# A change to a kernel

A Trainium2 kernel in raw Bass. Each change is traced through the code before it is run; then its result is given, and at the end why.

## The inputs

From the reference program:

~~~python
D_MODEL = 1024
BATCH = 1
SEQ = 256
DEPTH = 1
HEAD_DIM = 64
ROPE_DIM = HEAD_DIM // 4
ROPE_THETA = 500000.0
Q_BLOCK = 128
EPS = 1e-6
NEG_INF = -1e30
FORCED_SCORE = 1e6
NSA_HEADS = 8
NSA_KV_HEADS = 2
NSA_GROUP = NSA_HEADS // NSA_KV_HEADS
CMP_LEN = 32
CMP_STRIDE = 16
CMP_HIDDEN = 128
SLC_BLOCK = 64
SLC_TOPN = 8
WINDOW = 512
DSA_HEADS = 8
KV_LORA = 128
NOPE_DIM = HEAD_DIM - ROPE_DIM
IDX_HEADS = 8
IDX_DIM = 64
IDX_TOPK_MAX = 256
D_FF = ((8 * D_MODEL + 3 * 256 - 1) // (3 * 256)) * 256
IN_SPLITS = (NSA_HEADS * HEAD_DIM,) + (NSA_KV_HEADS * HEAD_DIM,) * 6 + (
    3 * NSA_HEADS, DSA_HEADS * HEAD_DIM, KV_LORA, ROPE_DIM, IDX_HEADS * IDX_DIM, IDX_DIM, IDX_HEADS)
IN_WIDTH = sum(IN_SPLITS)
GRID_W = 64
CTX_LEN = 256
CHUNK = 64
GLA_HEADS = 4
GLA_DK = 64
GLA_DV = 128
GLA_GATE_RANK = 16
GLA_GATE_TAU = 16.0
RET_HEADS = 4
RET_DK = 128
RET_DV = 128
RET_GAMMA_EXP0 = 5
ROPE_BASE = 10000.0
N_EXPERTS = 16
EC_CAPACITY_FACTOR = 2
EXPERT_FF = 1408
N_ADA = 6
def setup_inputs(seed=0):
    out = dict(first_inputs(seed))
    for name, value in second_inputs(seed + 1).items():
        if name != "x":
            out[name + "_2"] = value
    return out
def setup_inputs(seed=0):
    import zlib
    import numpy as np
    out = dict(_drawn_inputs(seed))
    spreads = {}
    factors = {'g_post_mix': 2.863,
     'g_post_ffn': 3.322,
     'cmp_pe': 2.953,
     'cmp_b1': 8.0,
     'cmp_b2': 8.0,
     'g_kv_norm': 3.778,
     'norm1_w_2': 5.189,
     'gla_gate_b_2': 5.672,
     'gla_norm_w_2': 8.0,
     'ret_norm_w_2': 8.0,
     'norm2_w_2': 5.898}
    for name, (base, spread) in spreads.items():
        noise = np.random.default_rng([zlib.crc32(name.encode()), seed]).standard_normal(out[name].shape)
        drawn = base * np.exp(spread * noise) if base else spread * noise
        out[name] = jnp.asarray(drawn.astype(out[name].dtype))
    for name, factor in factors.items():
        out[name] = (out[name] * factor).astype(out[name].dtype)
    return out
~~~

## The kernel

This version passes the check below. Parts that the changes do not touch are left out, as marked.

~~~python
import math
import numpy as np
import concourse.bass as bass
from concourse import mybir
from contextlib import ExitStack
F32 = mybir.dt.float32
U32 = mybir.dt.uint32
R32 = mybir.dt.float32r
ALU = mybir.AluOpType
ACT = mybir.ActivationFunctionType
AX = mybir.AxisListType
SLOT = 2048
# ... lines 13 to 110 left out
    tt = np.stack([p, p + 128], axis=1)
# ... lines 112 to 116 left out
        at, parts = 0, []
# ... lines 118 to 135 left out
ROWS = [("c1r", 1024), ("c2r", 1024), ("fin", 1024), ("b2v", 64), ("gnorm", 1024), ("gateb", 512), ("rlog", 8), ("posr", 512)]
# ... lines 137 to 148 left out
    def sig(self, name, *index):
        engine, lane, *event = name.split()
        key = f"{engine}_{lane}"
        if key not in self.sems:
            self.sems[key] = self.make(f"s_{key}")
        n = self.count[key] = self.count.get(key, 0) + 1
        if event:
            if self.dry:
                assert (name, *index) not in self.value, (name, index)
                self.value[(name, *index)] = n
            assert self.value[(name, *index)] == n, (name, index)
        self.latest[engine] = (self.sems[key], n)
        return self.sems[key], 1
    def at(self, name, *index):
        if self.dry:
            return None, 0
        engine, lane, _ = name.split()
        return self.sems[f"{engine}_{lane}"], self.value[(name, *index)]
# ... lines 167 to 171 left out
    def wait_ge(self, s, v):
        if s is not None and self.met.get(id(s), 0) < v:
            self.met[id(s)] = v
            self.e.wait_ge(s, v)
class Dry:
    def then_inc(self, s, n):
        return self
    def wait_ge(self, s, v):
        pass
# ... lines 181 to 188 left out
def build(nc, D, out, coff):
    ctx = ExitStack()
    with ctx:
# ... lines 192 to 196 left out
        sig, at, prev = book.sig, book.at, book.prev
# ... lines 198 to 200 left out
        X = sb("X", 2048)
# ... lines 202 to 207 left out
        arena = sb("arena", ARENA)
        PS = ctx.enter_context(nc.psum_tensor("PS", [128, 8, 512], F32))
        PSF = PS[:, :, :].rearrange("p b n -> p (b n)")
        Xv = X[:, :].rearrange("p (t d) -> p t d", t=2)
# ... lines 212 to 222 left out
        def two(v):
            return v.rearrange("p (t d) -> p t d", t=2)
        mods2, mc2, affs2, lg, gcol = al(2048), al(64), al(48), al(8), al(32)
# ... lines 226 to 233 left out
        prv = two(pr)
# ... lines 235 to 241 left out
        GTv, dupv = two(GT), two(dup)
# ... lines 243 to 252 left out
        Y1v = two(Y1)
# ... lines 254 to 263 left out
        hcv, CXv = hc.rearrange("p (k t) -> p k t", k=8), two(CX)
        pcv, pcr = two(pc[:, 0:1600]), two(pc)
        top[0] = base_c
        Y2, s22, GUH = al(2048), al(8), al(5632)
        Y2v = two(Y2)
# ... lines 269 to 276 left out
        pjv = two(pj)
        OG, OR = pjv[:, :, 512:1024], pjv[:, :, 1568:2080]
        after_pj = top[0]
        HH4 = al(2048)
        SGN = [al(32), al(32)]
        KEf = al(2048)
        Lf, QEf, QS, Ff, XL4 = al(1024), al(1024), al(64), al(16), al(2048)
        assert top[0] <= ARENA - 1536
        GZx, PM1 = mods2[:, 1024:1280], mods2[:, 1024:2048]
        scr = ring[:, KEPT * SLOT:NRAW * SLOT]
        TH, DM, RQT, RKT = scr[:, 0:2048], scr[:, 2048:4096], scr[:, 4096:5120], scr[:, 5120:6144]
        gqT, gkT, EKN, EQ1, EQ2 = scr[:, 6144:6656], scr[:, 6656:7168], scr[:, 7168:8192], scr[:, 8192:9216], scr[:, 9216:10240]
        tmpG, TG = EKN, [EQ1, EQ2]
        KEq = KEf.rearrange("p (c q n) -> p c q n", c=4, q=4)
        SXD, TK = [(1, 2), (0, 3)], EKN[:, 0:512].rearrange("p (c n) -> p c n", c=4)
        GW2, GBr2 = RQT[:, 0:512], RQT[:, 512:1024]
        HH5, HH6 = HH4[:, 0:1024], HH4[:, 1024:2048]
        places[id(HH5)], places[id(HH6)] = (HH5, rnd(HH4)[:, 0:1024]), (HH6, rnd(HH4)[:, 1024:2048])
        NMORE = 4
        top[0] = base2 - nc2
        XE, junkf, SLG, SGT = al(4096), al(2048), al(1024), al(1024)
# ... lines 298 to 304 stand in the diff
        SELr = rnd(mods2)[:, 0:1024]
        def C(name, lo=0, hi=None):
            late, o, w = coff[name]
            return (CT2 if late else CT)[:, o + lo:o + (w if hi is None else hi)]
        def PR(name, lo=0, hi=None):
            o, w = PO[name]
            return PT[:, o + lo:o + (w if hi is None else hi)]
        GWc, GBrc = PR("wuk"), PR("wuv")
        gn = PT[:, PO["wuk"][0]:PO["wuk"][0] + 1024]
        GZW = PR("wz").rearrange("p (k n) -> p k n", k=8)
        ident = C("ident")
        cosA = C("cosA").rearrange("p (t c) -> p t c", t=2).unsqueeze(2)
        sinA = C("sinA").rearrange("p (t c) -> p t c", t=2).unsqueeze(2)
        once = {k: sem(f"s_{k}") for k in ("c1", "x", "consts", "par", "c1r", "c2r", "b2v", "x2",
                                           "ctx", "gw", "rlog", "gateb", "consts2", "gw2", "gateb2", "gnorm", "fin", "posr", "out")}
        def loaded(name):
            return once[name], 16
        def row(name):
# ... lines 323 to 388 left out
        for S in PLAN:
# ... lines 390 to 392 left out
        for (S, i), j in HIGH.items():
# ... lines 394 to 423 left out
        def used(name, i):
# ... lines 425 to 432 left out
            if name == "egu":
                return at("pe moe gu", *i)
            if name == "ed":
                return at("pe moe dn", *i)
# ... lines 437 to 445 left out
        def tensor(e):
# ... lines 447 to 473 left out
            def gate_rows(q, bank):
                w.wait_ge(*loaded("consts"))
                w.wait_ge(*at("v gate col", q))
                for c in range(8):
                    i = mm(PS[:, bank + c // 4, 128 * (c % 4):128 * (c % 4) + 128], gcol[:, 8 * q + c:8 * q + c + 1].broadcast_to([128, 128]), ident, start=True, stop=True)
                i.then_inc(*sig("pe gate row", q))
            def norm(S, junk, banks, free):
                yield
                for k in range(0, 8, 2):
# ... lines 483 to 487 left out
                    for j in (k, k + 1):
                        for t in range(2):
                            i = tr(PS[:, b, 256 * (j % 2) + 128 * t:256 * (j % 2) + 128 * t + 128], two(junk)[:, t, 128 * j:128 * j + 128])
                    i.then_inc(*sig(f"pe {S} tr", k))
                    yield
            def norm_turned(S, junk, banks, free, after):
                for t in range(2):
                    w.wait_ge(*at(f"v {S} x{t}"))
                    for k in range(0, 8, 2):
                        for f in free(k, t):
                            w.wait_ge(*f)
                        for j in (k, k + 1):
                            i = tr(PS[:, banks[k // 2], 256 * (j % 2) + 128 * t:256 * (j % 2) + 128 * t + 128], two(junk)[:, t, 128 * j:128 * j + 128])
# ... lines 501 to 503 left out
            def dense(S, xh, xl, bank, free, tiles=False):
                groups, nk = DENSE[S]
                for n, (g, k0, kk) in enumerate(PLAN[S]):
# ... lines 507 to 509 left out
                    for t in range(2):
# ... lines 511 to 514 left out
                        for k in range(k0, k0 + kk):
                            w.wait_ge(*at(f"v {S} xl", k // 2))
                            c = slice((k - k0) * wc, (k - k0 + 1) * wc)
# ... lines 518 to 575 left out
            def attention(h):
# ... lines 577 to 579 left out
                for kind in ("slc", "win", "dsa"):
                    for t in range(2):
# ... lines 582 to 592 left out
                        for x in range(4):
# ... lines 594 to 601 left out
                            p = mm(PSF[:, o:o + n], qT, kT, start=True, stop=True)
# ... lines 603 to 756 left out
            norm_turned("nf", Y1, (0, 1, 2, 3), lambda k, t: [at("a gate row", 0), at("v out1 ot", 2), at("a out1 ot", 3)], lambda k: None)
# ... lines 758 to 777 left out
            def context():
                yield
                yield from norm("nc", pc, (5, 6, 7), lambda k: [at("v nc h", k - 6) if (k - 6) % 4 else at("a nc h", k - 6)] if k >= 6 else [at("a gate row", 0), at("a nf h", 6)])
# ... lines 781 to 813 left out
                L, KW = two(CX[:, 0:1024]), CX[:, 1024:2048].rearrange("p (d t n) -> p d t n", d=2, t=2)
# ... lines 815 to 862 left out
            gh = [tile(rnd(mods2)), tile(rnd(GUH))]
# ... lines 864 to 870 left out
            norm_turned("n2", junk3, (4, 5, 6, 7), lambda k, t: [at("a gu gt", 10), at("a gate row", 1), at("v ctx sr", 2), at("a ctx sr", 3)], lambda k: None)
            def w_in2():
# ... lines 873 to 876 left out
                for n, _ in enumerate(dense("in2", tile(rnd(HH4)), tile(rnd(XL4)), lambda g, t: 7 if t else 2, free)):
# ... lines 878 to 885 left out
            def gla():
# ... lines 887 to 893 left out
                L = two(Lf)
# ... lines 895 to 936 left out
                w.wait_ge(*at("a gate row", 2))
# ... lines 938 to 947 left out
                for s in range(4):
                    if s < 3:
                        w.wait_ge(*(at("v gla tk", s - 1) if s else at("v gla pm", 1, 1)))
                        for d in range(2):
                            c = 3 - s if d else s
                            z = 64 * (c % 2)
                            for r in range(2):
                                for hh in range(2):
                                    i = mm(PS[64 * hh:64 * hh + 64, d, 128 * r:128 * r + 128], KN[z:z + 64, d, c // 2, 128 * r + 64 * hh:128 * r + 64 * hh + 64],
                                           pjv[z:z + 64, c // 2, 512 + 256 * r + 128 * hh:640 + 256 * r + 128 * hh], start=True, stop=True)
# ... lines 958 to 1049 left out
            norm_turned("nr", junkf, (0, 1, 2, 3), lambda k, t: [at("a gate row", 3)], lambda k: logits(k - 2) if k else None)
# ... lines 1051 to 1083 left out
            for grp in range(4):
                for x, (f0, fw) in enumerate(THIRD):
# ... lines 1086 to 1090 left out
                    if n > 1:
                        w.wait_ge(*at("v moe he", n - 2))
                    for k in range(8):
# ... lines 1094 to 1100 left out
                        i.then_inc(*sig("pe moe gu", grp, x, k))
                    nch = fw // 128
                    w.wait_ge(*at("v moe he", n))
                    if n:
                        w.wait_ge(*at("a moe ht", n - 1))
# ... lines 1106 to 1108 left out
                    i.then_inc(*sig("pe moe ht", n))
                    n += 1
                if grp == 3:
                    w.wait_ge(*at("v moe he", 11))
                    for g3 in range(3):
                        w.wait_ge(*at("v moe ye", g3))
                        w.wait_ge(*at("a moe ye", g3))
                        for t in range(2):
                            for hh in range(2):
                                mm(PS[:, 2 * t + hh, :], SGT[:, 256 * g3 + 128 * t:256 * g3 + 128 * t + 128],
                                   YE[:, 1024 * g3 + 512 * hh:1024 * g3 + 512 * hh + 512], start=g3 == 0, stop=False)
                for c in range(NDOWN):
                    s = slot("ed", (grp, c))
                    w.wait_ge(*s.ready)
                    w.wait_ge(*at("a moe ht", n - 1))
                    if grp:
                        w.wait_ge(*at("v moe ye", grp - 1))
                        w.wait_ge(*at("a moe ye", grp - 1))
                    for hh in range(2):
                        for ee in range(4):
                            o = 1024 * ee + 512 * hh
                            i = mm(PS[32 * ee:32 * ee + 32, 6 + hh, :], HT[:, 128 * c + 32 * ee:128 * c + 32 * ee + 32], s.view[:, o:o + 512],
                                   start=c == 0, stop=c == 10, tile_position=(0, 32 * ee))
                    i.then_inc(*sig("pe moe dn", grp, c))
# ... lines 1133 to 1140 stand in the diff
            def stt(o, a, s, b, o0, o1):
                return e.scalar_tensor_tensor(out=o, in0=a, scalar=s, in1=b, op0=o0, op1=o1)
            def chain():
                w.wait_ge(*prev("v"))
            def silu(name, cols, cact, th):
                ov = cact.rearrange("p (k m) -> p k m", k=8)
                m = 32 // len(cols)
                for n, c in enumerate(cols):
                    t8 = th[:, 8 * n:8 * n + 8]
                    w.wait_ge(*at(f"a {name} th", n))
                    stt(t8, t8, 1.0, PR(c), ALU.add, ALU.mult).then_inc(*sig(f"v {name} th", n))
                    chain()
                    i = ts(ov[:, :, n * m:n * m + m], t8.unsqueeze(2).broadcast_to([128, 8, m]), 0.5, None, ALU.mult)
                    i.then_inc(*sig(*((f"v {name} cact",) if n == len(cols) - 1 else (f"v {name} part", n))))
            def ada(n):
                yield
                w.wait_ge(*at("pe ada out", n))
                w.wait_ge(*loaded("par"))
                for z in range(2):
                    c = 2 * (n - 24) + z
                    i = ts(mc2[:, 2 * c:2 * c + 2], PS[:, 7, 256 + 2 * z:258 + 2 * z], PR("ba2", c, c + 1), None, ALU.add)
                i.then_inc(*sig("v ada out", n))
                yield
            def vads(units):
                for n in units:
# ... lines 1166 to 1169 left out
                    for z in range(2):
# ... lines 1171 to 1177 left out
                        i = e.tensor_tensor_reduce(out=wv, in0=wv, in1=CB[:, 1024 * b:1024 * b + 1024], scale=1.0, scalar=0.0, op0=ALU.mult, op1=ALU.add, accum_out=o)
                        i.then_inc(*sig(*(("v vad use", n) if z else ("v vad",))))
                        yield
            def gate_col(q):
# ... lines 1182 to 1186 left out
                if q < 2:
                    i.then_inc(*sig("v gate"))
                    chain()
                    i = tt(o, o, PR(("gqm", "gqf")[q]), ALU.mult)
                i.then_inc(*sig("v gate col", q))
            def shift_bias(name, mcol, half):
                o = mcol.rearrange("p (n c) -> p n c", c=2)[:, 16 * half:16 * half + 16, 0]
                chain()
                tt(o, o, PR(name, 24 * half, 24 * half + 16), ALU.add).then_inc(*sig("v gate"))
            def silu_row(b):
                cb = CB[:, 1024 * b:1024 * b + 1024]
                w.wait_ge(*at("a cb th", b))
                stt(cb, CBT[:, 1024 * b:1024 * b + 1024], 1.0, cb, ALU.add, ALU.mult).then_inc(*sig("v cb"))
                chain()
                ts(cb, cb, 0.5, None, ALU.mult).then_inc(*sig("v cb set", b))
# ... lines 1202 to 1204 left out
            def affine(S, mcol, base_, which, g, dst):
                mv = mcol.rearrange("p (n c) -> p n c", c=2)
                chain()
                stt(dst[:, 0:8], mv[:, base_ + 8:base_ + 16, which], 1.0, g, ALU.add, ALU.mult)
                cp(dst[:, 8:16], mv[:, base_:base_ + 8, which]).then_inc(*sig(f"v {S} affine"))
            def norm(S, src, junk, st, banks, aff, dst, mine=(2, 6)):
                w.wait_ge(*at(f"g {S} rs"))
                ts(two(junk)[:, 0, :], src[:, 0, :], st[:, 2:3], None, ALU.mult).then_inc(*sig(f"v {S} x0"))
                yield
                for k in range(0, 8, 2):
                    if k in mine:
                        b = banks[k // 2 % len(banks)]
                        w.wait_ge(*at(f"pe {S} tr", k))
                        if aff is None:
                            cp(dst[:, 256 * k:256 * k + 512], PS[:, b, :]).then_inc(*sig(f"v {S} h", k))
                        else:
                            for j in (k, k + 1):
                                i = ts(dst[:, 256 * j:256 * j + 256], PS[:, b, 256 * (j % 2):256 * (j % 2) + 256], aff[:, j:j + 1], aff[:, 8 + j:9 + j], ALU.mult, ALU.add)
                            i.then_inc(*sig(f"v {S} h", k))
                    yield
            def norm_turned(S, src, junk, st, rs):
                for t in range(2):
                    w.wait_ge(*at(f"g {S} rs", t))
                    ts(two(junk)[:, t, :], src[:, t, :], st[:, rs + t:rs + t + 1], None, ALU.mult).then_inc(*sig(f"v {S} x{t}"))
# ... lines 1229 to 1244 left out
            def post(S, Y, s2, mrow, bank):
                def scaled(g, t):
                    c = slice(512 * g, 512 * g + 512)
                    w.wait_ge(*at(f"a {S} sq", g, t))
                    tt(Y[:, t, c], PS[:, bank(g, t), :], mrow[:, c], ALU.mult).then_inc(*sig(*((f"v {S} y", t) if g else (f"v {S}",))))
                def added(t):
                    w.wait_ge(*loaded("x2"))
                    w.wait_ge(*at(f"g {S} rs", t))
                    w.wait_ge(*at(f"v {S} y", t))
                    stt(Xv[:, t, :], Y[:, t, :], s2[:, 4 + t:5 + t], Xv[:, t, :], ALU.mult, ALU.add).then_inc(*sig(f"v {S} x", t))
# ... lines 1255 to 1263 left out
            for _ in norm("nx", Xv, junk1, st1, (0, 1, 2, 3), None, hT, ()):
# ... lines 1265 to 1278 left out
            for k in range(1, 8, 2):
                c = slice(256 * k, 256 * k + 256)
                ts(hT[:, c], hT[:, c], affs[:, k:k + 1], affs[:, 8 + k:9 + k], ALU.mult, ALU.add).then_inc(*sig("v nx aff", k))
# ... lines 1282 to 1312 left out
            def halves_of(dst, b):
                for z in range(2):
                    q = slice(64 * z, 64 * z + 64)
                    i = cp(dst[q, 256 * z:256 * z + 256], PS[q, b, 0:256])
                return i
            def prepare():
# ... lines 1319 to 1341 left out
                w.wait_ge(*at("g p rs"))
                for t in range(2):
                    i = ts(QT[:, 128 * t:128 * t + 128], prv[:, t, 1816:1944], stp[:, 2 + t:3 + t], None, ALU.mult)
# ... lines 1345 to 1347 left out
                ts(CKT, PS[:, 4, 0:256], PR("gkv"), None, ALU.mult).then_inc(*sig("v p ckt"))
                w.wait_ge(*at("a p gt"))
                ts(GT, GT, 0.5, 0.5, ALU.mult, ALU.add).then_inc(*sig("v p gt"))
# ... lines 1351 to 1353 left out
            def attention(h):
                L = f"a{h}"
                EX = hT[:, 1024 * h:1024 * h + 1024]
                rs, mxs, fac = (smalls[h][:, 4 * n:4 * n + 4] for n in range(3))
                i = 0
                for kind in ("slc", "win", "dsa"):
                    for t in range(2):
# ... lines 1361 to 1367 left out
                        for x in range(4):
                            o = 1024 * h + n * x
                            p = e.tensor_tensor_reduce(out=EX[:, 256 * x:256 * x + n], in0=PSF[:, o:o + n], in1=mk, scale=1.0, scalar=-3e38,
                                                       op0=ALU.add, op1=ALU.max, accum_out=mxs[:, x:x + 1])
                        p.then_inc(*sig(f"v {L}"))
                        chain()
                        ts(mxs, mxs, -0.125, None, ALU.mult).then_inc(*sig(f"v {L} mx", i))
# ... lines 1375 to 1377 left out
                        e.reciprocal(fac, rs).then_inc(*sig(f"v {L}"))
# ... lines 1379 to 1398 left out
            def indexer():
                chain()
                ts(wi.rearrange("p (t n) -> p t n", t=2), prv[:, :, 2536:2544], (8 ** -0.5) * (64 ** -0.5), None, ALU.mult).then_inc(*sig("v idx"))
                chain()
                for t in range(2):
# ... lines 1404 to 1406 left out
                    for h2 in range(4):
                        yield
                        w.wait_ge(*at("a idx rl", t, h2))
                        for z in range(2):
                            hd = 8 * t + 2 * h2 + z
                            chain()
                            if h2 == 0 and z == 0:
                                i = ts(IS_t, rl[:, z, :], wi[:, hd:hd + 1], None, ALU.mult)
                            else:
                                i = stt(IS_t, rl[:, z, :], wi[:, hd:hd + 1], IS_t, ALU.mult, ALU.add)
# ... lines 1417 to 1421 left out
                    for r in range(8):
# ... lines 1423 to 1426 left out
                        if r == 7:
                            chain()
                            ts(MSK[t][:, 0:n], IS_t, -2e38, NEG, ALU.is_ge, ALU.mult).then_inc(*sig("v idx"))
# ... lines 1430 to 1460 left out
            def compress():
# ... lines 1462 to 1464 left out
                def hidden(kv):
                    w.wait_ge(*at("a cmp th", kv))
                    stt(h1, h1, 1.0, h0, ALU.add, ALU.mult).then_inc(*sig("v cmp"))
                    chain()
                    ts(hidv[:, kv, :, 0:15], h1.rearrange("p (g n) -> p g n", g=2), 0.5, None, ALU.mult).then_inc(*sig("v cmp hid", kv))
                e.memset(HID, 0.0).then_inc(*sig("v cmp"))
                for kv in range(2):
# ... lines 1472 to 1489 left out
                    ts(h1, h1, 0.044715, 1.0, ALU.mult, ALU.add).then_inc(*sig("v cmp"))
# ... lines 1491 to 1496 left out
                for g in range(2):
                    q = slice(64 * g, 64 * g + 64)
                    ts(KCT[q, 16 * g:16 * g + 16], PS[q, 5, 16 * g:16 * g + 16], PR("b2k")[q, :], None, ALU.add)
# ... lines 1500 to 1510 left out
                for t in range(2):
# ... lines 1512 to 1526 left out
                    ts(sm_c, sm_c, 1e-30, None, ALU.max).then_inc(*sig("v cmp"))
# ... lines 1528 to 1573 left out
            w.wait_ge(*at("a gate row", 0))
            low("gu", 0)
            post("out1", Y1v, s21, mods[:, 0:1024], lambda g, t: 4 + 2 * t + g)
            norm_turned("nf", Xv, Y1, st2, 2)
# ... lines 1578 to 1583 left out
            def down_piece(j):
                if j < 11:
# ... lines 1586 to 1589 left out
                    halves("dn", j, rnd(GUH if j > 3 else mods2)[:, 512 * j:512 * j + 512], pieces(GU, 512 * j))
            def ffn():
                for n in range(22):
# ... lines 1593 to 1598 left out
                    if g is not None:
                        for t in range(2):
                            tf, b = th[:, 256 * t:256 * t + 256], 2 * (g % 2) + t
                            w.wait_ge(*at("a gu th", g, t))
                            stt(tf, tf, 1.0, PS[:, b, 0:256], ALU.add, ALU.mult).then_inc(*sig("v gu"))
# ... lines 1604 to 1607 left out
                            stt(GN[:, o:o + 256], tf, 0.5, PS[:, b, 256:512], ALU.mult, ALU.mult).then_inc(*sig("v gu gn", g, t))
                    yield
                yield
            def log_sigmoid(S, dst, x, u):
                chain()
                stt(u, x, -1.0, x, ALU.mult, ALU.max).then_inc(*sig(f"v {S} abs"))
                w.wait_ge(*at(f"a {S} ln"))
                return stt(dst, x, 0.0, u, ALU.min, ALU.subtract)
            def context():
# ... lines 1617 to 1635 left out
                L, KW = two(CX[:, 0:1024]), CX[:, 1024:2048].rearrange("p (d t n) -> p d t n", d=2, t=2)
# ... lines 1637 to 1641 left out
                ts(CX[:, 0:1024], CX[:, 0:1024], 1.0 / 16.0, None, ALU.mult).then_inc(*sig("v ctx L"))
# ... lines 1643 to 1658 left out
                for t in range(2):
                    for d in range(2):
                        i = ts(GAv[:, t, d, :], lg[:, 4 * d:4 * d + 4], C("posc", 2 * d + t, 2 * d + t + 1), None, ALU.mult)
# ... lines 1662 to 1667 left out
                ts(GAc, GAc, 128 ** -0.5, None, ALU.mult).then_inc(*sig("v ctx"))
# ... lines 1669 to 1696 left out
            w.wait_ge(*at("a gate row", 1))
            post("dn", Y2v, s22, mods[:, 1024:2048], lambda g, t: 2 - 2 * g + t)
            norm_turned("n2", Xv, junk3, st3, 2)
            for j in range(4):
                w.wait_ge(*at("a n2 h", 2 * j))
                halves("in2", j, rnd(HH4)[:, 512 * j:512 * j + 512], (hT2[:, 512 * j:512 * j + 512], rnd(XL4)[:, 512 * j:512 * j + 512]))
# ... lines 1703 to 1718 left out
            def mean_squares(S, n, T1):
                sv = SGN[n].rearrange("p (a t h) -> p a t h", a=4, t=2)
                for t in range(2):
                    w.wait_ge(*at(f"a {S} sq", t))
                    i = e.tensor_reduce(sv[:, 1, t, :], T1[:, 512 * t:512 * t + 512].rearrange("p (h d) -> p h d", h=4), AX.X, ALU.add)
                    i.then_inc(*sig(*((f"v {S} ms",) if t else (f"v {S}",))))
            def head_norm(S, n, O, c0):
                sv = SGN[n].rearrange("p (a t h) -> p a t h", a=4, t=2)
                w.wait_ge(*at(f"g {S} rs"))
                chain()
                for t in range(2):
                    for h in range(4):
                        o = O[:, t, 128 * h:128 * h + 128]
                        i = stt(o, o, sv[:, 2, t, h:h + 1], pjv[:, t, c0 + 128 * h:c0 + 128 * h + 128], ALU.mult, ALU.mult)
                i.then_inc(*sig(f"v {S} hn"))
            def gates():
                for n, c0 in ((0, 1056), (1, 3104)):
                    w.wait_ge(*loaded("gnorm"))
                    for t in range(2):
                        gg = pjv[:, t, c0:c0 + 512]
                        w.wait_ge(*at("a ret th", n, t))
                        stt(gg, TG[n][:, 512 * t:512 * t + 512], 1.0, gg, ALU.add, ALU.mult).then_inc(*sig("v ret"))
                    chain()
                    for t in range(2):
                        gg = pjv[:, t, c0:c0 + 512]
                        stt(gg, gg, 0.5, gn[:, 512 * n:512 * n + 512], ALU.mult, ALU.mult).then_inc(*sig("v ret"))
# ... lines 1745 to 1753 left out
            def gla():
                w.wait_ge(*loaded("consts2"))
                L = two(Lf)
# ... lines 1757 to 1761 left out
                stt(QEf, Lf, -1.0, Lf, ALU.mult, ALU.max).then_inc(*sig("v glag abs"))
                yield
                w.wait_ge(*at("a glag ln"))
                stt(Lf, Lf, 0.0, QEf, ALU.min, ALU.subtract).then_inc(*sig("v gla"))
                chain()
                ts(Lf, Lf, 1.0 / 16.0, None, ALU.mult).then_inc(*sig("v gla L"))
# ... lines 1768 to 1778 left out
                def states(s, x):
                    for z in range(2):
                        q = slice(64 * z, 64 * z + 64)
# ... lines 1782 to 1796 left out
                stt(QE, E1, 0.125, gqT.rearrange("p (c t) -> p c t", c=2).unsqueeze(1).broadcast_to([128, 2, 2, 256]), ALU.mult, ALU.mult)
                w.wait_ge(*at("g gla ke0"))
                for z in range(2):
                    q = slice(64 * z, 64 * z + 64)
# ... lines 1801 to 1815 left out
                for s in range(4):
                    if s < 3:
                        w.wait_ge(*at("pe gla st", s))
                        chain()
                        for z in range(2):
                            q = slice(64 * z, 64 * z + 64)
# ... lines 1822 to 1844 left out
            def retention():
# ... lines 1846 to 1875 left out
                for h in range(4):
# ... lines 1877 to 1880 left out
                    stt(pjv[:, h % 2, 2080:2592], PS[:, 3, :], 128 ** -0.5, DM[:, 512 * h:512 * h + 512], ALU.mult, ALU.mult).then_inc(*sig("v ret pr", h))
# ... lines 1882 to 1885 left out
                for t in range(2):
# ... lines 1887 to 1889 left out
                    ts(sv[:, 0, t, :], sv[:, 0, t, :], 1.0 / 128, None, ALU.mult).then_inc(*sig("v ret"))
# ... lines 1891 to 1910 left out
            w.wait_ge(*at("a gate row", 2))
            for g in range(2):
                for t in range(2):
                    c = slice(512 * g, 512 * g + 512)
                    w.wait_ge(*out_ready("out2", g, t))
                    tt(Y3v[:, t, c], PS[:, 4 * t + g, :], mods2[:, c], ALU.mult).then_inc(*sig("v out2 y", g, t))
                    chain()
                    tt(Xv[:, t, c], Xv[:, t, c], Y3v[:, t, c], ALU.add).then_inc(*sig("v out2 x", g, t))
            norm_turned("nr", Xv, junkf, st4, 4)
            for k in (2, 6):
                w.wait_ge(*at("pe nr tr", k))
                for j in (k, k + 1):
                    i = ts(hT2[:, 256 * j:256 * j + 256], PS[:, k // 2, 256 * (j % 2):256 * (j % 2) + 256], affs2[:, 16 + j:17 + j], affs2[:, 24 + j:25 + j], ALU.mult, ALU.add)
                i.then_inc(*sig("v nr h", k))
            def high2(t):
                c = slice(1024 * t, 1024 * t + 1024)
                chain()
                cp(H2[0][:, c], junkf[:, c]).then_inc(*sig("v rt h1", t))
            def low2(t):
                c = slice(1024 * t, 1024 * t + 1024)
                w.wait_ge(*at("v rt h1", t))
                tt(H2[1][:, c], junkf[:, c], H2[0][:, c], ALU.subtract).then_inc(*sig("v rt h2", t))
            high2(0)
            for t in range(2):
# ... lines 1935 to 1937 left out
                ts(s4[:, t:t + 1], s4[:, t:t + 1], -1.0, None, ALU.mult).then_inc(*sig("v rt mx", t))
            high2(1)
            for t in range(2):
# ... lines 1941 to 1943 left out
                ts(AFv[:, t, :], AFv[:, t, :], s4[:, 4 + t:5 + t], None, ALU.mult).then_inc(*sig("v rt af", t))
# ... lines 1945 to 1953 left out
            ts(AT[0:16, :], AT[0:16, :], 0.0, None, ALU.is_lt).then_inc(*sig("v rt top"))
# ... lines 1955 to 1958 left out
            stt(RKN, PS[:, 4, 0:32], 1.0, MK, ALU.add, ALU.mult).then_inc(*sig("v rt rank"))
# ... lines 1960 to 1967 left out
                tt(selection(SLG, t), selection(SELr, t), AFv[:, t, :].unsqueeze(2).broadcast_to([128, 16, 32]), ALU.mult).then_inc(*sig("v rt slg", t))
            for k in range(1, 8, 2):
                w.wait_ge(*at("pe rt xe", k))
                ts(XEv[:, k], PS[:, (5, 6, 7, 0)[k % 4], :].rearrange("p (g s) -> p g s", g=4), affs2[:, 16 + k:17 + k], affs2[:, 24 + k:25 + k], ALU.mult, ALU.add).then_inc(*sig("v rt xe", k))
            w.wait_ge(*at("pe rt sgt", 0))
            cp(SGT[:, 0:512], PS[:, 1, :]).then_inc(*sig("v rt sgt"))
            n = 0
            for grp in range(4):
                for x, (f0, fw) in enumerate(THIRD):
                    b = 2 * (n % 2)
                    ta = TA[:, 512 * (n % 2):512 * (n % 2) + fw]
                    w.wait_ge(*at("a moe ta", n))
                    stt(ta, ta, 1.0, PS[:, b, 0:fw], ALU.add, ALU.mult).then_inc(*sig("v moe"))
                    if n > 2:
                        w.wait_ge(*at("pe moe ht", n - 3))
                    chain()
                    stt(HE[:, f0:f0 + fw], ta, 0.5, PS[:, b + 1, 0:fw], ALU.mult, ALU.mult).then_inc(*sig("v moe he", n))
                    n += 1
# ... lines 1986 to 2002 stand in the diff
            def load(name, dst, src):
                e.dma_start(dst, src).then_inc(once[name], 16)
            def chain():
                w.wait_ge(*prev("a"))
            def silu(name, cols, th):
                for n, c in enumerate(cols):
                    act(th[:, 8 * n:8 * n + 8], PR(c), ACT.Tanh, scale=0.5).then_inc(*sig(f"a {name} th", n))
            def ada(n):
                part = ada_part(n)
                w.wait_ge(*at("pe ada mm", n))
                act(part, PS[:, 7, 0:256], ACT.Copy).then_inc(*sig("a ada acc", n))
                yield
                yield
            def adas(first, last):
                for n in range(first, last):
                    yield from ada(n)
            def norm(S, src, junk, st, banks, aff, dst, free=(), mine=(0, 4)):
                for f in free:
                    w.wait_ge(*f)
                for t in range(2):
                    act(two(junk)[:, t, :], src[:, t, :], ACT.Square, scale=1.0 / 32, accum_out=st[:, t:t + 1]).then_inc(*sig(f"a {S} sq", t))
                w.wait_ge(*at(f"g {S} rs"))
                act(two(junk)[:, 1, :], src[:, 1, :], ACT.Identity, scale=st[:, 3:4]).then_inc(*sig(f"a {S} x1"))
                yield
                for k in range(0, 8, 2):
                    if k in mine:
                        b = banks[k // 2 % len(banks)]
                        w.wait_ge(*at(f"pe {S} tr", k))
                        if aff is None:
                            act(dst[:, 256 * k:256 * k + 512], PS[:, b, :], ACT.Copy).then_inc(*sig(f"a {S} h", k))
                        else:
                            for j in (k, k + 1):
                                i = act(dst[:, 256 * j:256 * j + 256], PS[:, b, 256 * (j % 2):256 * (j % 2) + 256], ACT.Identity,
                                        scale=aff[:, j:j + 1], bias=aff[:, 8 + j:9 + j])
                            i.then_inc(*sig(f"a {S} h", k))
                    yield
            def norm_turned(S, src, junk, st, free):
                for t in range(2):
                    w.wait_ge(*free[t])
                    act(two(junk)[:, t, :], src[:, t, :], ACT.Square, scale=1.0 / 32, accum_out=st[:, t:t + 1]).then_inc(*sig(f"a {S} sq", t))
            def turned(S, banks, aff, dst):
                for k in range(0, 8, 2):
                    w.wait_ge(*at(f"pe {S} tr", k))
                    for j in (k, k + 1):
                        i = act(dst[:, 256 * j:256 * j + 256], PS[:, banks[k // 2], 256 * (j % 2):256 * (j % 2) + 256], ACT.Identity,
                                scale=aff[:, j:j + 1], bias=aff[:, 8 + j:9 + j])
# ... lines 2049 to 2059 left out
            def gate_row(q, bank, dst):
                w.wait_ge(*at("pe gate row", q))
                act(dst.rearrange("p (a n) -> p a n", a=2), PS[:, bank:bank + 2, :], ACT.Copy).then_inc(*sig("a gate row", q))
            def post(S, g, s2, junk, bank):
                for t in range(2):
                    w.wait_ge(*out_ready(S, g, t))
                    chain()
                    act(junk, PS[:, bank(g, t), :], ACT.Square, scale=1.0 / 32, accum_out=s2[:, 2 * g + t:2 * g + t + 1]).then_inc(*sig(f"a {S} sq", g, t))
            load("c1r", CB[:, 0:1024], row("c1r"))
            load("x", Xv, D["x"].rearrange("(t p) d -> p t d", p=128))
# ... lines 2070 to 2072 left out
            act(CBT[:, 0:1024], CB[:, 0:1024], ACT.Tanh, scale=0.5).then_inc(*sig("a cb th", 0))
            for _ in norm("nx", Xv, junk1, st1, (0, 1, 2, 3), None, hT, [loaded("x")], (0, 2, 4, 6)):
                pass
            load("par", PT[:, 64:NPAR], D["params"][:, 64:NPAR])
            load("c2r", CB[:, 1024:2048], row("c2r"))
# ... lines 2078 to 2081 left out
            for k in range(0, 8, 2):
                c = slice(256 * k, 256 * k + 256)
                act(hT[:, c], hT[:, c], ACT.Identity, scale=affs[:, k:k + 1], bias=affs[:, 8 + k:9 + k]).then_inc(*sig("a nx aff", k))
            w.wait_ge(*loaded("c2r"))
            act(CBT[:, 1024:2048], CB[:, 1024:2048], ACT.Tanh, scale=0.5).then_inc(*sig("a cb th", 1))
# ... lines 2087 to 2097 left out
            def prepare():
# ... lines 2099 to 2101 left out
                load("b2v", b2v, row("b2v"))
                chain()
                for t in range(2):
                    i = act(QT[:, 128 * t:128 * t + 128], prv[:, t, 1816:1944], ACT.Square, scale=128 ** -0.5, accum_out=stp[:, t:t + 1])
                i.then_inc(*sig("a p sq"))
                act(GTv, prv[:, :, 1280:1304], ACT.Tanh, scale=0.5).then_inc(*sig("a p gt"))
# ... lines 2108 to 2121 left out
            def attention(h):
                L = f"a{h}"
                EX, PTt = hT[:, 1024 * h:1024 * h + 1024], X[:, 1024 * h:1024 * h + 1024]
                rs, mxs = smalls[h][:, 0:4], smalls[h][:, 4:8]
                for i in range(6):
# ... lines 2127 to 2129 left out
                    for x in range(4):
                        s = EX[:, 256 * x:256 * x + n]
                        p = act(s, s, ACT.Exp, scale=0.125, bias=mxs[:, x:x + 1], accum_out=rs[:, x:x + 1])
# ... lines 2133 to 2163 left out
            def compress():
                h0, h1 = hh_[:, 0:30], hh_[:, 30:60]
                for kv in range(2):
# ... lines 2167 to 2172 left out
                    act(h1, h1, ACT.Tanh, scale=math.sqrt(2 / math.pi)).then_inc(*sig("a cmp th", kv))
# ... lines 2174 to 2176 left out
                for t in range(2):
                    w.wait_ge(*at("v cmp sub", t))
                    act(SC, SC, ACT.Exp, scale=0.125).then_inc(*sig("a cmp ex", t))
# ... lines 2180 to 2202 left out
            load("x2", Xv, D["x"].rearrange("(t p) d -> p t d", p=128))
# ... lines 2204 to 2210 left out
            norm_turned("nf", Xv, Y1, st2, [at("v out1 x", 0), at("v out1 x", 1)])
            turned("nf", (0, 1, 2, 3), affs[:, 16:32], hT)
            top_half("gu", 1)
            def ffn():
                for n in range(22):
# ... lines 2216 to 2223 left out
                    if g is not None:
                        for t in range(2):
# ... lines 2226 to 2228 left out
                            act(th[:, 256 * t:256 * t + 256], PS[:, 2 * (g % 2) + t, 0:256], ACT.Tanh, scale=0.5).then_inc(*sig("a gu th", g, t))
                    yield
                yield
            def log_sigmoid(S, u):
                w.wait_ge(*at(f"v {S} abs"))
                act(u, u, ACT.Exp, scale=-1.0).then_inc(*sig(f"a {S} exp"))
                chain()
                act(u, u, ACT.Ln, bias=1.0).then_inc(*sig(f"a {S} ln"))
            def context():
# ... lines 2238 to 2240 left out
                load("rlog", rl_, row("rlog"))
                load("ctx", CXv, D["ctx"].rearrange("(t p) d -> p t d", p=128))
                load("gw", GWc[0:32, :], D["gate_w"])
                load("gateb", GBrc, row("gateb"))
# ... lines 2245 to 2300 left out
            load("gateb2", GBr2, row("gateb"))
            w.wait_ge(*at("v vad use", UNITS_DN[-1]))
            load("posr", EQ1[:, 0:512], row("posr"))
            norm_turned("n2", Xv, junk3, st3, [at("v dn x", 0), at("v dn x", 1)])
            turned("n2", (4, 5, 6, 7), affs2[:, 0:16], hT2)
            top_half("in2", 1)
            load("gnorm", gn, row("gnorm"))
            def w_in2():
                for n in range(len(PLAN["in2"])):
# ... lines 2310 to 2318 left out
                    if n == 2:
                        gate_row(2, 4, mods2[:, 0:1024])
                    yield
            def squares(S, O, T1, ready):
                for t in range(2):
                    w.wait_ge(*ready[t])
                    chain()
                    act(T1[:, 512 * t:512 * t + 512], O[:, t, :], ACT.Square, scale=128 ** -0.5).then_inc(*sig(f"a {S} sq", t))
            def gates():
                for n, c0, g in ((0, 1056, 5), (1, 3104, 6)):
                    w.wait_ge(*at("v gla ke"))
                    for t in range(2):
                        w.wait_ge(*at("v in2 ev" if t else "a in2 ev", g))
                        act(TG[n][:, 512 * t:512 * t + 512], pjv[:, t, c0:c0 + 512], ACT.Tanh, scale=0.5).then_inc(*sig("a ret th", n, t))
                    yield
            def decays():
                w.wait_ge(*loaded("consts2"))
                w.wait_ge(*at("v ctx lg"))
                for h in range(4):
                    act(DM[:, 512 * h:512 * h + 512], C("Rm"), ACT.Exp, scale=lg[:, 4 + h:5 + h])
                    i = act(TH[:, 512 * h:512 * h + 512], C("Rp"), ACT.Exp, scale=lg[:, h:h + 1])
# ... lines 2340 to 2343 left out
                for d in range(2):
                    for h in range(4):
                        i = act(TH[:, 1024 * d + 256 * h:1024 * d + 256 * h + 256], EQ1[:, 256 * d:256 * d + 256], ACT.Exp, scale=lg[:, 4 * d + h:4 * d + h + 1])
                i.then_inc(*sig("a ret ga"))
                yield
            def gla():
# ... lines 2350 to 2352 left out
                for d in range(2):
                    w.wait_ge(*at("pe gla kn", d))
                    act(EKN[:, 512 * d:512 * d + 512], PS[:, d, :], ACT.Exp, scale=-1.0).then_inc(*sig("a gla kn", d))
                yield
                QSv = QS.rearrange("p (d c n) -> p d c n", d=2, c=2)[:, :, :, 0:8]
                for d in range(2):
                    for c in range(2):
# ... lines 2360 to 2363 left out
                        act(EQ2[:, o:o + 256], PS[:, c, 0:256], ACT.Exp, scale=-1.0)
# ... lines 2365 to 2404 left out
            gate_row(3, 2, mods2[:, 1024:2048])
            for g in range(2):
                for t in range(2):
                    c = slice(512 * g, 512 * g + 512)
                    w.wait_ge(*at("v out2 x", g, t))
                    act(two(junkf)[:, t, c], Xv[:, t, c], ACT.Square, scale=1.0 / 32, accum_out=st4[:, 2 * g + t:2 * g + t + 1]).then_inc(*sig("a nr sq", g, t))
            for k in (0, 4):
                w.wait_ge(*at("pe nr tr", k))
                for j in (k, k + 1):
                    i = act(hT2[:, 256 * j:256 * j + 256], PS[:, k // 2, 256 * (j % 2):256 * (j % 2) + 256], ACT.Identity, scale=affs2[:, 16 + j:17 + j], bias=affs2[:, 24 + j:25 + j])
                i.then_inc(*sig("a nr h", k))
            for t in range(2):
                w.wait_ge(*at("v rt mx", t))
                act(AFv[:, t, :], PS[:, 4 + t, 0:16], ACT.Exp, bias=s4[:, t:t + 1], accum_out=s4[:, 2 + t:3 + t]).then_inc(*sig("a rt ex", t))
            w.wait_ge(*at("v nr affine"))
            for k in range(0, 8, 2):
                w.wait_ge(*at("pe rt xe", k))
                act(XEv[:, k], PS[:, (5, 6, 7, 0)[k % 4], :].rearrange("p (g s) -> p g s", g=4), ACT.Identity, scale=affs2[:, 16 + k:17 + k], bias=affs2[:, 24 + k:25 + k]).then_inc(*sig("a rt xe", k))
            w.wait_ge(*at("pe rt sgt", 1))
            act(SGT[:, 512:1024], PS[:, 2, :], ACT.Copy).then_inc(*sig("a rt sgt"))
            w.wait_ge(*at("v rt slg", 1))
            w.wait_ge(*at("pe rt xe", 7))
            load("fin", fn, row("fin"))
            n = 0
            for grp in range(4):
                for x, (f0, fw) in enumerate(THIRD):
                    w.wait_ge(*at("pe moe gu", grp, x, 7))
                    if n > 1:
                        w.wait_ge(*at("v moe he", n - 2))
                    act(TA[:, 512 * (n % 2):512 * (n % 2) + fw], PS[:, 2 * (n % 2), 0:fw], ACT.Tanh, scale=0.5).then_inc(*sig("a moe ta", n))
                    w.wait_ge(*at("pe moe ht", n))
                    if grp:
                        w.wait_ge(*at("pe moe dn", grp - 1, 10))
                    act(HT[:, f0:f0 + fw], PS[:, 4, 0:fw], ACT.Copy).then_inc(*sig("a moe ht", n))
                    n += 1
# ... lines 2440 to 2447 stand in the diff
                w.wait_ge(*prev("g"))
            def rstd(S, *index, dst, ms):
                e.tensor_scalar(dst, ms, EPS, None, ALU.add).then_inc(*sig(f"g {S}"))
                chain()
                e.tensor_tensor(dst, dst, C("half").broadcast_to([128, dst.shape[1]]), ALU.pow).then_inc(*sig(f"g {S} rs", *index))
            def rstd_of_two(S, t, dst, a, b):
                w.wait_ge(*at(f"a {S} sq", 1, t))
                w.wait_ge(*at(f"a {S} sq", 0, t))
                e.tensor_scalar(dst, a, b, EPS, ALU.add, ALU.add).then_inc(*sig(f"g {S}"))
                chain()
                e.tensor_tensor(dst, dst, C("half"), ALU.pow).then_inc(*sig(f"g {S} rs", t))
            w.wait_ge(*loaded("consts"))
            w.wait_ge(*at("a nx sq", 1))
            rstd("nx", dst=st1[:, 2:4], ms=st1[:, 0:2])
            w.wait_ge(*at("pe in1 slot", len(PLAN["in1"]) - 1))
            e.memset(KZ, 0.0).then_inc(*sig("g p kz"))
            w.wait_ge(*at("a p sq"))
            rstd("p", dst=stp[:, 2:4], ms=stp[:, 0:2])
            for t in range(2):
                rstd_of_two("out1", t, s21[:, 4 + t:5 + t], s21[:, t:t + 1], s21[:, 2 + t:3 + t])
            for t in range(2):
                w.wait_ge(*at("a nf sq", t))
                rstd("nf", t, dst=st2[:, 2 + t:3 + t], ms=st2[:, t:t + 1])
            w.wait_ge(*at("a nc sq", 1))
            rstd("nc", dst=stc[:, 2:4], ms=stc[:, 0:2])
            for t in range(2):
                rstd_of_two("dn", t, s22[:, 4 + t:5 + t], s22[:, t:t + 1], s22[:, 2 + t:3 + t])
            for t in range(2):
                w.wait_ge(*at("a n2 sq", t))
                rstd("n2", t, dst=st3[:, 2 + t:3 + t], ms=st3[:, t:t + 1])
            w.wait_ge(*at("pe in2 z"))
            e.memset(KEf, 0.0).then_inc(*sig("g gla ke0"))
            w.wait_ge(*at("pe gla pre", 1))
            w.wait_ge(*at("pe gla qe", 1, 1))
            e.memset(Lf, 0.0)
            e.memset(PM1, 0.0).then_inc(*sig("g gla pm"))
            for S, n in (("gla", 0), ("ret", 1)):
                w.wait_ge(*at(f"v {S} ms"))
                rstd(S, dst=SGN[n][:, 16:24], ms=SGN[n][:, 8:16])
# ... lines 2487 to 2494 stand in the diff
                s = PLACE[k][0]
                src = SRC[k][0]
                for b in BEFORE[k]:
                    w.wait_ge(*used(*b))
                e.dma_start(slot(*k).view, src).then_inc(s_ring[s], 16)
            for t in range(2):
                w.wait_ge(*at("v fin out", t))
                e.dma_start(out[128 * t:128 * t + 128, :], Xv[:, t, :]).then_inc(once["out"], 16)
            w.wait_ge(once["out"], 32)
        for program in (tensor, vector, scalar, gpsimd, sync):
            program(Dry())
        book.restart(False)
        block = ctx.enter_context(nc.Block())
        @block.sync
        def _(e):
            sync(e)
        @block.gpsimd
        def _(e):
# ... lines 2513 to 2529 left out
def _col(v):
    return v.reshape(-1, 128).T
def layout(I):
    I = {k: np.asarray(v) for k, v in I.items()}
# ... lines 2534 to 2537 left out
    t = [I[k][0].T.reshape(24, 2, 128, 1024).transpose(0, 2, 1, 3).reshape(24, 128, SLOT) for k in ("w_ada", "w_ada_2")]
# ... lines 2539 to 2546 left out
    gate, up = I["w_gate_up"][0][:, 0:2816], I["w_gate_up"][0][:, 2816:]
    gu = [x[:, f:f + 256] for f in range(0, 2816, 256) for x in (gate, up)]
# ... lines 2549 to 2576 left out
    put("b1", I["cmp_b1"][0].T)
# ... lines 2578 to 2590 left out
    for name, v in (("c1r", I["c"][0]), ("c2r", I["c_2"][0]), ("fin", I["final_norm_w_2"]), ("b2v", I["cmp_b2"][0, 1]),
# ... lines 2592 to 2608 left out
~~~

## The check

Each version is built for the chip and then run in the instruction-level simulator with its race detector on. The run must end, and the outputs must be finite and agree with the reference within bounds. A version can fail by a data race, a semaphore race, a deadlock, NaN or inf, wrong values, a read of memory that it has not written, or a refusal by the build. The simulator fills memory that was never written with NaN and refuses most reads of bytes that still belong to an earlier tile.

## Change 1, to the kernel above

~~~diff
--- before.py
+++ after.py
@@ -298,7 +298,7 @@
         st4, AF, s4, AT, m8, MK, RKN = al(8), al(32), al(8), al(256), al(8), al(32), al(32)
         assert top[0] <= after_pj and after_pj + 2048 <= ARENA - NMORE * SLOT
         Y3, YE, SEL, TA = XE[:, 0:2048], XE, mods2[:, 0:1024], SLG
-        Y3v = two(Y3)
+        Y3v, FW = two(Y3), HH4
         MKv, AFv, XEv = two(MK), two(AF), XE.rearrange("p (g k s) -> p k g s", g=4, k=8)
         HE, HT, fn = junkf[:, 0:1408], hT2[:, 0:1408], SEL
         H2 = [rnd(HH4), rnd(junkf)]
@@ -1133,8 +1133,8 @@
             for t in range(2):
                 for hh in range(2):
                     w.wait_ge(*(at("a moe ye", 3) if hh else at("v moe ye", 3)))
-                    i = mm(PS[:, 2 * t + hh, :], SGT[:, 768 + 128 * t:896 + 128 * t], YE[:, 3072 + 512 * hh:3584 + 512 * hh], start=False, stop=True)
-                i.then_inc(*sig("pe moe out", t))
+                    mm(PS[:, 2 * t + hh, :], SGT[:, 768 + 128 * t:896 + 128 * t], YE[:, 3072 + 512 * hh:3584 + 512 * hh], start=False, stop=True).then_inc(
+                        *sig("pe moe out", t, hh))
         def vector(e):
             w = Waits(e)
             tt, ts, cp = e.tensor_tensor, e.tensor_scalar, e.tensor_copy
@@ -1986,17 +1986,30 @@
                 w.wait_ge(*at("pe moe dn", grp, 10))
                 cp(YE[:, 1024 * grp:1024 * grp + 512], PS[:, 6, :]).then_inc(*sig("v moe ye", grp))
             T = XE[:, 0:1024]
-            for t in range(2):
-                w.wait_ge(*at("pe moe out", t))
-                chain()
-                w.wait_ge(*at("a gate row", 3))
-                tt(T, PSF[:, 1024 * t:1024 * t + 1024], mods2[:, 1024:2048], ALU.mult).then_inc(*sig("v fin"))
-                chain()
-                tt(Xv[:, t, :], Xv[:, t, :], T, ALU.add).then_inc(*sig("v fin x", t))
+            def columns(t, hh):
+                c = slice(512 * hh, 512 * hh + 512)
+                w.wait_ge(*at("pe moe out", t, hh))
+                chain()
+                tt(T[:, c], PS[:, 2 * t + hh, :], mods2[:, 1024 + 512 * hh:1536 + 512 * hh], ALU.mult).then_inc(*sig("v fin"))
+                chain()
+                tt(Xv[:, t, c], Xv[:, t, c], T[:, c], ALU.add).then_inc(*sig("v fin x", hh, t))
+            def weighted(t):
+                w.wait_ge(*at("v fin x", 1, t))
+                tt(FW[:, 1024 * t:1024 * t + 1024], Xv[:, t, :], fn, ALU.mult).then_inc(*sig("v fin w", t))
+            w.wait_ge(*at("a gate row", 3))
             w.wait_ge(*loaded("fin"))
-            for t in range(2):
-                w.wait_ge(*at("g fin rs", t))
-                stt(Xv[:, t, :], Xv[:, t, :], st4[:, 2 + t:3 + t], fn, ALU.mult, ALU.mult).then_inc(*sig("v fin out", t))
+            columns(0, 0)
+            columns(0, 1)
+            weighted(0)
+            columns(1, 0)
+            columns(1, 1)
+            weighted(1)
+            w.wait_ge(*at("v fin w", 0))
+            w.wait_ge(*at("g fin rs", 0))
+            ts(Xv[:, 0, :], FW[:, 0:1024], st4[:, 4:5], None, ALU.mult).then_inc(*sig("v fin out", 0))
+            w.wait_ge(*at("v fin w", 1))
+            w.wait_ge(*at("g fin rs", 1))
+            ts(Xv[:, 1, :], FW[:, 1024:2048], st4[:, 5:6], None, ALU.mult).then_inc(*sig("v fin out", 1))
         def scalar(e):
             w = Waits(e)
             act = e.activation
@@ -2440,8 +2453,10 @@
                 w.wait_ge(*at("pe moe dn", grp, 10))
                 act(YE[:, 1024 * grp + 512:1024 * grp + 1024], PS[:, 7, :], ACT.Copy).then_inc(*sig("a moe ye", grp))
             for t in range(2):
-                w.wait_ge(*at("v fin x", t))
-                act(two(junkf)[:, t, :], Xv[:, t, :], ACT.Square, scale=1.0 / 32, accum_out=st4[:, t:t + 1]).then_inc(*sig("a fin sq", t))
+                for hh in range(2):
+                    c = slice(512 * hh, 512 * hh + 512)
+                    w.wait_ge(*at("v fin x", hh, t))
+                    act(two(junkf)[:, t, c], Xv[:, t, c], ACT.Square, scale=1.0 / 32, accum_out=st4[:, 2 * hh + t:2 * hh + t + 1]).then_inc(*sig("a fin sq", hh, t))
         def gpsimd(e):
             w = Waits(e)
             def chain():
@@ -2487,8 +2502,7 @@
             for t in range(2):
                 rstd_of_two("nr", t, st4[:, 4 + t:5 + t], st4[:, t:t + 1], st4[:, 2 + t:3 + t])
             for t in range(2):
-                w.wait_ge(*at("a fin sq", t))
-                rstd("fin", t, dst=st4[:, 2 + t:3 + t], ms=st4[:, t:t + 1])
+                rstd_of_two("fin", t, st4[:, 4 + t:5 + t], st4[:, t:t + 1], st4[:, 2 + t:3 + t])
         def sync(e):
             w = Waits(e)
             for k in ORDER:
~~~

### Trace

1. The diff, in order.
 - Setup: a new name `FW`, the same view as `HH4` (2048 columns).
 - Tensor tail: four last matmuls, banks `2t+hh`, each now increments `pe moe out` with indices (t, hh), instead of one per t.
 - Vector tail: `columns(t, hh)` on 512 columns, `weighted(t)` into `FW`, then two final `ts` with `st4[:, 4:5]` and `st4[:, 5:6]`. The waits on `a gate row` 3 and `fin` move to the front.
 - Scalar tail: four Square activations, sums in `st4` columns `2*hh + t`, signal `a fin sq` (hh, t).
 - GpSimd tail: `rstd_of_two("fin", t, ...)` into `st4[:, 4+t]`.

2. `FW`: do live bytes share its space? `after_pj = top[0]` is followed directly by `HH4 = al(2048)`, so HH4 starts at `after_pj`. The line `assert top[0] <= after_pj and after_pj + 2048 <= ARENA - NMORE * SLOT` comes after XE, junkf, SLG, SGT and st4 are allocated. These therefore end at or before HH4, and the extra ring slots begin at or after its end. HH4 is also not inside mods2, X or hT2. Layout closes.

3. Among the earlier users of HH4: `H2 = [rnd(HH4), rnd(junkf)]`. Vector writes it in `high2` and reads it in `low2`; the tensor engine reads it for the gather. The matmuls that read H2 are left out. Is the first FW write after all of them? Before the expert loop the vector program waits `pe rt xe` for k = 1, 3, 5, 7, and before `weighted(0)` it waits `pe moe out` (0,0) and (0,1). These are the last matmuls printed in the tensor program. The Trainium skill's TensorE page says matmuls start and complete in program order, so any earlier matmul reading HH4 has finished. Vector's own `low2` reads lie behind many chains. No printed expert-phase line writes HH4. The write is ordered.

4. Tensor signals. Loop trips: (0,0) bank 0, (0,1) bank 1, (1,0) bank 2, (1,1) bank 3. Each stops a sum begun with `start=g3 == 0` in its own bank. `sig` keeps (name, t, hh) unique, and the reader `at("pe moe out", t, hh)` uses the same order. YE columns 3072 to 3584 are written by vector, 3584 to 4096 by scalar; the wait picks `v moe ye` 3 for hh 0 and `a moe ye` 3 for hh 1. Flags are unchanged.

5. PSUM conflict: vector may read bank 0 while matmuls still write banks 1, 2 and 3. The PSUM page forbids two engines on one bank and quadrant at once; different banks are clean. No printed matmul returns to a bank after its `pe moe out`. The old code read two banks after both matmuls; the new read is one bank after its own.

6. `columns`, first trip (0,0). T is XE[:, 0:1024], which is also YE's group 0. Its last readers are the g3 = 0 matmuls, which precede `pe moe out` (0,0) on the tensor queue. For T[:, 512:1024], scalar's old write `a moe ye` 0 was waited on by the tensor engine before those reads. Operands: one PSUM input of 512 fp32, one SBUF slice `mods2[:, 1024 + 512*hh : 1536 + 512*hh]`, SBUF output: legal. The chain before the add covers T. Trip (1,0) rewrites T[:, 0:512]: its `chain()` takes the latest vector signal, `v fin w` 0, on the same semaphore lane as `v fin x` (0,0), and later in count. The earlier reader is thus complete. Trip (1,1) chains on `v fin x` (0,1).

7. Semaphore counts on lane v_fin: columns(0,0) gives 1 and 2, columns(0,1) 3 and 4, weighted(0) 5, then 6, 7, 8, 9 and weighted(1) 10, outputs 11 and 12. Each vector increment after a first is behind a chain or a wait on its predecessor: weighted(0) waits for 4, columns(1,0) for 5, weighted(1) for 9. Output 0 waits `v fin w` 0, which is already met; could 11 overtake 10? It also waits `g fin rs` 0, which does not imply 10. The VectorE page describes a strict FIFO with a drain between instructions, and both increments come from the one engine. Output 1 waits explicitly for `v fin w` 1, count 10. If 11 could fire first, that wait would be met by the wrong increment; strict FIFO execution on one engine gives 10 before 11. The same lane pattern occurs with weighted(0)'s neighbours, but there chains close it.

8. Is that point in step 7 new in kind? Elsewhere two vector increments on one lane run without a wait between, as in `norm_turned`, where `x0` and `x1` are separated only by a GpSimd wait. The order there rests on the same in-order engine, so the FIFO statement carries both.

9. `fn` and mods2: `fn` is SEL, mods2[:, 0:1024]. `w.wait_ge(*loaded("fin"))` and the gate wait precede `columns(0, 0)`. Scalar issues that load before its expert loop, so no cycle arises. `weighted` has fn's data.

10. Scalar squares. First: reads Xv[:, 0, 0:512] after `v fin x` (0,0). Meanwhile vector writes Xv[:, 0, 512:1024], disjoint, and `weighted(0)` only reads. Junk goes to junkf; HE's last tensor reads are closed by scalar's own earlier wait `pe moe ht` 11. The four outputs cover disjoint quarters. Sums land in columns 0, 2, 1, 3.

11. st4 reuse: columns 0 to 3 held the nr sums, read by GpSimd before `g nr rs`; vector's nr normalisation waited on that, and scalar is far downstream. Columns 4 and 5 were read by vector's nr `ts`, also upstream of `a fin sq`. GpSimd may overwrite them.

12. GpSimd: `rstd_of_two` waits `a fin sq` (1, t) and (0, t), matching the signals' (hh, t). It adds `st4[:, t]`, `st4[:, 2+t]` and EPS, then raises to the power with `C("half")`, the form used for nr. Squares scaled by 1/32 sum to the mean over 1024.

13. Final `ts`: writes Xv[:, 0, :] after `g fin rs` 0, hence after both squares read that row, and after `v fin w` 0. The value is x·fn·rstd, the old product in another order. Output DMAs wait `v fin out` t.

14. Liveness: vector waits on no square until all four columns are issued; scalar and GpSimd need only vector's earlier steps.

15. Weighing: no fault found. The riskiest new access is the `FW` write over HH4, closed by the wait on `pe moe out` and the layout assertion. A smaller risk is the increment order in step 7. The forecast is a pass.

Verdict before the run: it passes the check (chance of passing: 88 in 100).

### Result

The version passed the check.

## Why change 1 passed

A near version failed with a data race:

~~~text
RaceCondition: Single-core race (core 0)
READ(arena) without proper synchronization with prior op WRITE(arena) which is DVE instruction #967, but this READ is only synchronized with DVE instructions through #966.
Prior Instruction I-3073 : DVE TensorTensor wait:S[s_v_fin]>=9 out=[dt.float32@arena_set+14300:[[23533, 128], [1, 1024]]] in=[dt.float32@X_set+1024:[[2048, 128], [1, 1024]], dt.float32@arena_set:[[23533, 128], [1, 1024]]] op=AluOpType.mult  update:S[s_v_fin]++1
[cut]
~~~

From that version to this one:

~~~diff
--- before.py
+++ after.py
@@ -2005,6 +2005,8 @@
             columns(1, 1)
             weighted(1)
+            w.wait_ge(*at("v fin w", 0))
             w.wait_ge(*at("g fin rs", 0))
             ts(Xv[:, 0, :], FW[:, 0:1024], st4[:, 4:5], None, ALU.mult).then_inc(*sig("v fin out", 0))
+            w.wait_ge(*at("v fin w", 1))
             w.wait_ge(*at("g fin rs", 1))
             ts(Xv[:, 1, :], FW[:, 1024:2048], st4[:, 5:6], None, ALU.mult).then_inc(*sig("v fin out", 1))
~~~

The easiest place to break was the last read of `FW`. `weighted(1)` writes `FW[:, 1024:2048]`, and almost at once `ts(Xv[:, 1, :], FW[:, 1024:2048], ...)` reads it on the same engine.

All these signals share lane `s_v_fin`: the four `columns` calls and `weighted(0)` reach 9, `weighted(1)` gives 10, and the outputs give 11 and 12. The other wait before the last `ts`, `g fin rs` 1, follows `a fin sq` (1, 1), which waits for `v fin x` (1, 1), count 9. It therefore covers the columns but not `weighted(1)`. `w.wait_ge(*at("v fin w", 1))` supplies count 10.

The near version lacked it. Its message names a DVE multiply that waits `S[s_v_fin]>=9`, reads `X_set+1024` and writes 1024 arena columns: this is `weighted(1)`, instruction #967. The later read was "only synchronized with DVE instructions through #966". The reader is not printed, but the only later instruction in the code that reads those columns is the last `ts`.

The added wait on `v fin w` 0 emits nothing: `Waits` has already met 9 on that semaphore, above 5. The rule that same-engine program order is not enough comes from the message, and the Trainium skill's VectorE page says the same of a read after write.

On a chip. No chip run of this version is shown, and a pass in the simulator leaves that open.

The trace in hindsight. The forecast was right, but the deciding read was only half treated. Step 7 quoted the wait on count 10 yet used it for increment order; step 13 named `v fin w` 0 for row 0, and no step asked whether row 1 of `FW` is visible to its reader. Step 15 names another access as riskiest.

Step 7 is false in two phrases. "Each vector increment after a first is behind a chain or a wait on its predecessor": 11 waits for no count 10, and 12 waits for 10, not 11. "The VectorE page describes a strict FIFO": that wording stands on the TensorE and PSUM pages, while the VectorE page says the drain is not a data-visibility fence.

Steps 2, 3 and 10 rested partly on left-out lines. The pass settles, in the simulator, layout and the order of 10 and 11.

To carry over. When a change adds a VectorE write that a later VectorE instruction reads with no explicit drain between, count the semaphore value that each wait before the reader implies, and check that one of them reaches the writer's own increment or that of a later VectorE compute instruction; a wait through other engines may stop one short.
